# A change to a kernel

A Trainium2 kernel in Tile. Each change is traced through the code before it is run; then its result is given, and at the end why.

## The inputs

From the reference program:

~~~python
D_MODEL = 1024
BATCH = 1
SEQ = 256
DEPTH = 2
HEAD_DIM = 64
ROT_DIM = HEAD_DIM // 4
ROPE_THETA = 500000.0
BLOCK_Q = 128
NORM_EPS = 1e-6
N_EVEN = (DEPTH + 1) // 2
N_ODD = DEPTH // 2
A_HEADS = 8
A_KV_HEADS = 2
IDX_HEADS = 8
IDX_DIM = 32
IDX_ROT = IDX_DIM // 4
TOPK_MAX = 256
B_HEADS = 8
DILATED_PATTERNS = ((128, 1), (512, 4), (2048, 16))
EVEN_SPLITS = (A_HEADS * HEAD_DIM, A_KV_HEADS * HEAD_DIM, A_KV_HEADS * HEAD_DIM,
               IDX_HEADS * IDX_DIM, IDX_DIM, IDX_HEADS,
               B_HEADS * HEAD_DIM, B_HEADS * HEAD_DIM, B_HEADS * HEAD_DIM)
EVEN_IN = sum(EVEN_SPLITS)
EVEN_MIX = (A_HEADS + B_HEADS) * HEAD_DIM
C_HEADS = 8
C_NOPE = 64
C_ROPE = 32
C_V = 64
Q_LORA = 256
KV_LORA = 128
D_RNN = 512
RG_BLOCKS = 8
RG_BW = D_RNN // RG_BLOCKS
CONV_W = 4
RG_C = 8.0
ODD_SPLITS = (Q_LORA, KV_LORA, C_ROPE, D_RNN, D_RNN)
ODD_IN = sum(ODD_SPLITS)
ODD_MIX = C_HEADS * C_V + D_RNN
D_FF = 3584
N_EXPERTS = 8
TOP_K = 2
D_FF_EXPERT = 3584
~~~

The reference program's inputs, by name, type and shape:

~~~text
x: float32 [1, 256, 1024]
ev_norm_mix: float32 [1, 1024]
ev_w_in: float32 [1, 1024, 2600]
ev_w_out: float32 [1, 1024, 1024]
ev_norm_ffn: float32 [1, 1024]
ffn_w_gate: float32 [1, 1024, 3584]
ffn_w_up: float32 [1, 1024, 3584]
ffn_w_down: float32 [1, 3584, 1024]
od_norm_mix: float32 [1, 1024]
od_w_in: float32 [1, 1024, 1440]
mla_q_norm: float32 [1, 256]
mla_w_uq: float32 [1, 256, 768]
mla_kv_norm: float32 [1, 128]
mla_w_ukv: float32 [1, 128, 1024]
rg_conv_w: float32 [1, 4, 512]
rg_conv_b: float32 [1, 512]
rg_w_a: float32 [1, 8, 64, 64]
rg_b_a: float32 [1, 512]
rg_w_x: float32 [1, 8, 64, 64]
rg_b_x: float32 [1, 512]
rg_lambda: float32 [1, 512]
od_w_out: float32 [1, 1024, 1024]
od_norm_ffn: float32 [1, 1024]
moe_router: float32 [1, 1024, 8]
moe_w_gate: float32 [1, 8, 1024, 3584]
moe_w_up: float32 [1, 8, 1024, 3584]
moe_w_down: float32 [1, 8, 3584, 1024]
final_norm: float32 [1024]
~~~

## The kernel

This version passes the check below. Parts that the changes do not touch are left out, as marked.

~~~python
from contextlib import ExitStack
import numpy as np
import concourse.bass as bass
import concourse.tile as tile
from concourse import mybir
F32 = mybir.dt.float32
F32R = mybir.dt.float32r
BF16 = mybir.dt.bfloat16
I32 = mybir.dt.int32
AF = mybir.ActivationFunctionType
ALU = mybir.AluOpType
AXX = mybir.AxisListType.X
PSUM = bass.MemoryType.PSUM
P = 128
S = 256
NT = 2
D = 1024
KD = 8
FF = 3584
NC = 7
NE = 8
CAP = 128
EPS = 1e-6
NEG = -1e30
PICKED = -3e38
TOPK = 64
AHEAD = 3
# ... lines 28 to 34 stand in the diff
CE = {}
_o = 0
for _n, _w in (("ccA", 32), ("ssA", 32), ("ccI", 16), ("ssI", 16), ("cnt", 384), ("cb", 256)):
    CE[_n] = (_o, _o + _w)
    _o += _w
CE_W = _o
CB = {}
_o = 0
for _n, _w in (("idb", 128), ("tri", 128), ("mB", 256), ("low", 128), ("ones", 128)):
# ... lines 44 to 49 stand in the diff
               ("cbias", 4), ("ba", 4), ("bx", 4), ("lam", 4), ("rt", 64)):
    SV[_n] = (_o, _o + _w)
    _o += _w
SV_W = _o
def trunk(tc, I, out):
    nc = tc.nc
    ctx = ExitStack()
# ... lines 57 to 66 stand in the diff
        nc.sync.dma_start(cf, I["cf"])
        sv = glob.tile([P, SV_W], F32, name="sv")
        nc.sync.dma_start(xs[:, :, 512:1024], I["x"][1])
        nc.sync.dma_start(sv, I["sv"])
        cb = glob.tile([P, CB_W], BF16, name="cb")
        def c_f(n):
            return cf[:, CF[n][0]:CF[n][1]]
        def c_b(n):
            return cb[:, CB[n][0]:CB[n][1]]
        def c_s(n):
            return sv[:, SV[n][0]:SV[n][1]]
        idn = c_f("idn")
        sq = glob.tile([P, 512], BF16, name="sq")
        ones = glob.tile([P, P], F32, name="ones")
# ... lines 81 to 83 left out
        def pstile(w=512):
            return ps.tile([P, 512], F32, name="pst", tag="pst")[:, :w]
        def load(src, w, parts=1):
            t = rawp.tile([P, 4096], F32, name="raw", tag="raw")
            n = w // parts
            for i in range(0, w, n):
                nc.sync.dma_start(t[:, i:i + n], src[:, i:i + n])
            return t
        def behind(ins, prev):
            tc.add_manual_dep(ins.ins, prev.ins.name,
                              mybir.DependencyInfo(mybir.DependencyClass.NoSync, mybir.DependencyReason.DATA),
                              reason="order")
            return ins
        def carve(*shapes):
            t = rawp.tile([P, 4096], F32, name="raw", tag="raw")
            o, r = 0, []
            for sh in shapes:
                n = int(np.prod(sh))
                a = t[:, o:o + n]
                o += n
                names = "abcd"[:len(sh)]
                if len(sh) > 1:
                    a = a.rearrange(f"p ({' '.join(names)}) -> p {' '.join(names)}",
# ... lines 107 to 146 stand in the diff
                r = self.ready.pop(0)
                assert r[0].shape[-1] == w
                return r
        ws = Stream()
        for n, w in (("w_idx", 592), ("w_qa", 1024), ("w_kva", 1024), ("w_qb", 1024), ("w_kb", 1024), ("w_vb", 1024)):
            ws.chunk(I[n], [w] * (2 if n == "w_kva" else 4), 4 if n in ("w_idx", "w_qa") else 1)
        for n in range(2):
            ws.chunk(I["w_eo"][n], [1024] * 4)
        for c in range(NC + 1):
            if c < NC:
                ws.chunk(I["f_gu"][2 * c], [1024] * 4)
                ws.chunk(I["f_gu"][2 * c + 1], [1024] * 4)
            if c > 0:
                ws.chunk(I["f_d"][c - 1], [1024] * 4)
        ws.chunk(I["w_c"], [832] * 4)
        ws.chunk(I["w_xr"], [1024] * 4)
        ws.chunk(I["w_uqkv"], [768, 768, 1024])
# ... lines 164 to 175 stand in the diff
            for o, a, b, st, sp in group:
                ins.append(nc.tensor.matmul(o, a[0], b[0], start=st, stop=False))
                ins.append(nc.tensor.matmul(o, a[w], b[1 - w], start=False, stop=False))
            for o, a, b, st, sp in group:
                ins.append(nc.tensor.matmul(o, a[1 - w], b[w], start=False, stop=sp))
            if prev is not None:
                for i in ins:
                    behind(i, prev)
            return ins[-1]
# ... lines 185 to 204 left out
        def trans_split(src, ks, gain, H, L):
            for k0 in range(ks.start, ks.stop, 2):
                n = min(2, ks.stop - k0)
                pt = pstile().rearrange("p (k t) -> p k t", k=2)
                for k in range(n):
                    for tt in range(NT):
                        last = nc.tensor.transpose(pt[:, k, tt * P:(tt + 1) * P], src(k0 + k, tt), idn)
# ... lines 212 to 223 left out
        class Norm:
            def __init__(self, gain, pool=None, fp=None):
                self.gain, self.fp = gain, fp
                self.ss = tiny.tile([P, 2, NT], F32, name="ss", tag="ss")
                if fp is None:
                    self.H = pool.tile([P, KD, S], F32R, name="hTH", tag="hTH")
                    self.L = pool.tile([P, KD, S], F32R, name="hTL", tag="hTL")
            def half(self, n, squares=True):
                ks = range(4 * n, 4 * n + 4)
                def src(k, tt):
                    return xs[:, tt, k * P:(k + 1) * P]
                if self.fp is None:
                    last = trans_split(src, ks, self.gain, self.H, self.L)
                else:
                    for k in range(ks.start, ks.stop, 2):
                        pt = pstile().rearrange("p (k t) -> p k t", k=2)
                        for i in range(2):
                            for tt in range(NT):
                                last = nc.tensor.transpose(pt[:, i, tt * P:(tt + 1) * P], src(k + i, tt), idn)
# ... lines 243 to 249 left out
            def squares(self, n, prev=None):
                for tt in range(NT):
                    i = sumsq(xs[:, tt, n * 512:(n + 1) * 512], sq, self.ss[:, n, tt:tt + 1])
                    if prev is not None:
                        behind(i, prev)
# ... lines 255 to 316 left out
            def __init__(self, b, qT, kT, masks, va, cnt, o, pool, pairs=False):
                self.b, self.ns, self.w = b, b + 1, (b + 1) * P
                self.qT, self.kT, self.masks, self.va, self.cnt = qT, kT, masks, va, cnt
                self.o, self.pool, self.pairs = o, pool, pairs
            def scores(self):
                w = self.w
                sc = pb.tile([P, 2, 512], F32, name="pbt", tag="pbt")
# ... lines 324 to 333 left out
            def turn(self):
                self.pT = self.pool.tile([P, 2, 4, P], F32, name="pT", tag="pT")
                for st in range(self.ns):
                    tp = pstile().rearrange("p (h q) -> p h q", h=4)
                    for h in range(4):
                        nc.tensor.transpose(tp[:, h, :], self.e[:, h, st * P:(st + 1) * P], idn)
                    if self.cnt is None:
                        self.copy = nc.scalar.activation(self.pT[:, st], tp, AF.Copy)
                    else:
                        j = self.b + st
                        m = self.cnt[:, None, j * P:(j + 1) * P].to_broadcast([P, 4, P])
                        nc.vector.tensor_tensor(self.pT[:, st], tp, m, op=ALU.mult)
# ... lines 346 to 351 left out
                rc = tiny.tile([P, 4], F32, name="rc", tag="rc")
# ... lines 353 to 358 left out
        def attend(units, after, before={}):
# ... lines 360 to 371 left out
        def transposes(dst, blocks, rows=P):
# ... lines 373 to 379 left out
        hp = hs_.enter_context(tc.tile_pool(name="hp", bufs=1, reuse_waits="tile"))
        with ExitStack() as ph:
            ev = ph.enter_context(tc.tile_pool(name="ev", bufs=1, reuse_waits="tile"))
            ew = ph.enter_context(tc.tile_pool(name="ew", bufs=2, reuse_waits="tile"))
# ... lines 384 to 422 left out
                acc = ew.tile([P, S], F32, name="acc", tag="acc")
# ... lines 424 to 527 left out
        with ExitStack() as ph:
            ff = ph.enter_context(tc.tile_pool(name="ff", bufs=1, reuse_waits="tile"))
            fw = ph.enter_context(tc.tile_pool(name="fw", bufs=2, reuse_waits="tile"))
            hH, hL, rm = norm.H, norm.L, norm.rstd()
            rb = None
            y = []
            for n in range(2):
                y.append(pb.tile([P, NT, 512], F32, name=f"y{n}", tag="pbt"))
            def ff_down(c, aH, aL):
                for f in range(4):
                    wH, wL = ws.next(1024)
                    group = []
# ... lines 540 to 547 left out
            for c in range(NC):
                aH = fw.tile([P, 4, S], F32R, name="aH", tag="aH")
                aL = fw.tile([P, 4, S], F32R, name="aL", tag="aL")
                for f in range(4):
                    gu = pstile().rearrange("p (a t) -> p a t", a=2)
# ... lines 553 to 568 left out
            _, aH, aL = pend
            turned = None
            for n in range(2):
                m = slice(n * 512, (n + 1) * 512)
                for f in range(0, 4, 2):
                    wH, wL = ws.next(1024)
# ... lines 575 to 577 left out
                    for g in groups if f else [groups[0] + groups[1]]:
                        mm3(g, 1, turned)
                    if n == 1 and f == 0:
                        turned = norm.half(0)
                for tt in range(NT):
                    nc.vector.tensor_tensor(xs[:, tt, m], xs[:, tt, m], y[n][:, tt, :], op=ALU.add)
            norm.half(1)
# ... lines 585 to 590 stand in the diff
            cq, qf, kf = carve((NT, 416), (NT, 8, 96), (NT, 8, 96))
            gr, xr, cn, bdo = carve((4, S), (4, 3 + S), (NT, 384), (1024,))
            bd = bdo.rearrange("p (a j c) -> p a j c", a=2, j=4)
            nc.gpsimd.dma_start(bd, I["bd"])
            nc.gpsimd.memset(xr[:, :, 0:3], 0.0)
            hH, hL, rm = norm.H, norm.L, norm.rstd()
            def proj_ch(dst, hfs):
# ... lines 598 to 670 left out
            def gates():
                for g, dst in ((0, tr), (1, ti)):
                    for j2 in range(2):
                        pt = pstile().rearrange("p (a t) -> p a t", a=2)
                        for a in range(2):
                            j = j2 * 2 + a
                            nc.tensor.matmul(pt[:, a, :], bd[:, g, j, :], xc[:, j, :], start=True, stop=True)
                            nc.scalar.activation(dst[:, j, :], pt[:, a, :], AF.Tanh, scale=0.5,
                                                 bias=hb[:, g * 4 + j:g * 4 + j + 1])
                for j in range(4):
                    nc.scalar.activation(th[:, j, :], tr[:, j, :], AF.Tanh, scale=sp4[:, j:j + 1], bias=sp4[:, j:j + 1])
                for j in range(4):
                    nc.scalar.activation(av[:, j, :], tr[:, j, :], AF.Exp, scale=sm4[:, j:j + 1], bias=sm4[:, j:j + 1])
# ... lines 684 to 715 left out
            hnH = mo.tile([P, NT, D], F32R, name="hnH", tag="hnH")
            hnL = mo.tile([P, NT, D], F32R, name="hnL")
# ... lines 718 to 736 left out
            for a in (1, 0):
                for n in range(2):
                    for k0 in range(4 * a, 4 * a + 4, 2):
                        turned = None
                        if a == 0 and n == 1 and k0 == 2:
                            lps = pb.tile([P, 2, 512], F32, name="lps", tag="pbt")
                            turned = norm.half(0)
                        wH, wL = ws.next(1024)
                        group = []
# ... lines 746 to 751 left out
                        for g in ([group] if k0 != 2 or n == 0 else [group[0::NT], group[1::NT]]):
                            mm3(g, 1, turned)
                    if a == 0:
                        for tt in range(NT):
                            d = xs[:, tt, n * 512:(n + 1) * 512]
                            nc.vector.tensor_tensor(d, d, pts[n][tt], op=ALU.add)
            norm.half(1)
# ... lines 759 to 766 stand in the diff
            gate = mo.tile([P, NT, NE], F32, name="gate")
            den = mo.tile([P, NT], F32, name="den")
            two = mo.tile([P, NT, 8], F32, name="two")
            nc.vector.memset(two, 3.0e38)
            lg = mo.tile([P, NT, NE], F32, name="lg")
            nc.vector.tensor_copy(lg, lps[:, :, 0:NE])
            for tt in range(NT):
                nc.vector.max(top[:, tt, :], lg[:, tt, :])
            nc.vector.tensor_copy(two[:, :, 0:2], top[:, :, 0:2])
            for tt in range(NT):
# ... lines 777 to 796 stand in the diff
                nc.vector.scalar_tensor_tensor(nm, top[:, :, 0], -1.0, rm, op0=ALU.mult, op1=ALU.mult)
                for tt in range(NT):
                    r, b = rm[:, tt:tt + 1], nm[:, tt:tt + 1]
                    nc.scalar.activation(gate[:, tt, :], lg[:, tt, :], AF.Exp, bias=b, scale=r)
                    nc.scalar.activation(den[:, tt:tt + 1], top[:, tt, 1:2], AF.Exp, bias=b, scale=r)
                nc.vector.tensor_scalar(den, den, 1.0, None, op0=ALU.add)
# ... lines 803 to 898 stand in the diff
                for tt in range(NT):
                    sumsq(xs[:, tt, n * 512:(n + 1) * 512], sq, fss[:, tt, n:n + 1])
            def last_rstd():
# ... lines 902 to 965 stand in the diff
            cnt = nc.values_load(mci[0:1, 0:1], min_val=0, max_val=S)
            with tc.If(cnt > CAP):
                with tc.tile_pool(name="dr", bufs=1, space=bass.MemoryType.DRAM) as dr:
                    rd = dr.tile([NE, P, NT, 2], F32, name="rd")
                    for e in range(NE):
                        nc.sync.dma_start(rd[e], route[:, :, :, e])
                    with tc.For_i(0, NE, 1) as e:
# ... lines 973 to 997 stand in the diff
                    nc.vector.scalar_tensor_tensor(of[:, tt, c], xs[:, tt, c], fr[:, tt:tt + 1], gf[:, c],
                                                   op0=ALU.mult, op1=ALU.mult)
                    nc.sync.dma_start(out[0, tt * P:(tt + 1) * P, c], of[:, tt, c])
def _rope_table(rot):
    half = rot // 2
    inv = (1.0 / (np.float32(500000.0) ** (np.arange(half, dtype=np.float32) * np.float32(2.0 / rot)))).astype(np.float32)
    ang = (np.arange(S, dtype=np.float32)[:, None] * inv[None, :]).astype(np.float32)
# ... lines 1005 to 1008 left out
def _consts():
    import ml_dtypes
    cf = np.zeros((P, CF_W), np.float32)
    ce = np.zeros((P, CE_W), np.float32)
    cb = np.zeros((P, CB_W), np.float32)
    def put(n, v):
        if n in CF:
            cf[:, CF[n][0]:CF[n][1]] = v
        else:
            ce[:, CE[n][0]:CE[n][1]] = v
# ... lines 1019 to 1025 stand in the diff
        put("ss" + n, ss)
    d = np.arange(S)[:, None] - np.arange(S)[None, :]
    cnt = ((d >= 0) & (d <= 128)) * 1 + ((d >= 0) & (d <= 512) & (d % 4 == 0)) + ((d >= 0) & (d % 16 == 0))
    put("cnt", np.concatenate([cnt[0:P, 0:P].T, cnt[P:, 0:P].T, cnt[P:, P:].T], 1))
    tri = np.where(d[:P, :P] < 0, NEG, 0.0)
    put("cb", np.concatenate([np.zeros((P, P)), tri], 1))
    putb("idb", np.eye(P))
    putb("tri", tri)
# ... lines 1034 to 1040 stand in the diff
        k, n = w.shape
        return np.ascontiguousarray(w.reshape(k // P, P, n).transpose(1, 0, 2).reshape(P, -1))
    def ch(w):
        n = w.shape[1]
        return np.ascontiguousarray(
            w.reshape(KD, P, n // 512, 4, P).transpose(2, 1, 3, 0, 4).reshape(n // 512, P, 4096))
    def halves(w):
        return w.reshape(P, 4, 2, 512).transpose(0, 2, 1, 3).reshape(P, 4096)
    def col(v):
# ... lines 1050 to 1056 stand in the diff
    A["w_idx"] = kt(np.concatenate([qi, ki, wi], 1))
    A["w_qa"] = kt(qa.reshape(D, 8, 64)[:, perm].reshape(D, 512))
    A["w_kva"] = kt(np.concatenate([ka, va], 1))
    A["w_qb"], A["w_kb"], A["w_vb"] = kt(qb), kt(kb), kt(vb)
    wo = g["ev_w_out"][0]
    wo = np.concatenate([wo[:512].reshape(8, 64, D)[perm].reshape(512, D), wo[512:]], 0)
    A["w_eo"] = np.stack([kt(wo[:, :512]), kt(wo[:, 512:])])
    gu = np.stack([ch(g["ffn_w_gate"][0]), ch(g["ffn_w_up"][0])], 1).reshape(NC, 2, P, 2, 2, 1024)
# ... lines 1065 to 1093 left out
        A[n] = np.ascontiguousarray(
            g[k][0].reshape(NE, KD, P, NC, 512).transpose(0, 3, 2, 1, 4).reshape(NE, NC, P, 4096))
# ... lines 1096 to 1099 left out
def kernel(**inputs):
    import concourse.bacc as bacc
    from concourse.bass_utils import run_bass_kernel_spmd
    A = _layout(inputs)
    nc = bacc.Bacc("TRN2", target_bir_lowering=False, num_devices=1)
    I = {}
    arrays = {}
    for n, a in A.items():
        arrays["in_" + n] = np.ascontiguousarray(a)
        I[n] = nc.dram_tensor("in_" + n, a.shape, mybir.dt.from_np(a.dtype), kind="ExternalInput").ap()
# ... lines 1110 to 1114 left out
~~~

## The check

Each version is built for the chip and then run in the instruction-level simulator with its race detector on. The run must end, and the outputs must be finite and agree with the reference within bounds. A version can fail by a data race, a semaphore race, a deadlock, NaN or inf, wrong values, a read of memory that it has not written, or a refusal by the build. The simulator fills memory that was never written with NaN and refuses most reads of bytes that still belong to an earlier tile. Tile gives a tile its slot at its first write; tiles of one tag take their slots in the order in which the code first writes them, while other ready work may be reordered; a deadlock over slots is found when the kernel is built.

## Change 1, to the kernel above

~~~diff
--- before.py
+++ after.py
@@ -28,7 +28,7 @@
 DEBUG = {}
 CF = {}
 _o = 0
-for _n, _w in (("idn", 128), ("iota", 128), ("ccM", 64), ("ssM", 64)):
+for _n, _w in (("idn", 128), ("ccM", 64), ("ssM", 64)):
     CF[_n] = (_o, _o + _w)
     _o += _w
 CF_W = _o
@@ -44,6 +44,12 @@
     CB[_n] = (_o, _o + _w)
     _o += _w
 CB_W = _o
+CM = {}
+_o = 0
+for _n, _w in (("iota", 128), ("dG", 128), ("dS", 128), ("fold", 128)):
+    CM[_n] = (_o, _o + _w)
+    _o += _w
+CM_W = _o
 SV = {}
 _o = 0
 for _n, _w in (("g_em", 8), ("g_ef", 8), ("g_om", 8), ("g_of", 8), ("g_q", 2), ("g_kv", 1), ("cw", 16),
@@ -57,10 +63,11 @@
     with ctx:
         glob = ctx.enter_context(tc.tile_pool(name="glob", bufs=1))
         tiny = ctx.enter_context(tc.tile_pool(name="tiny", bufs=2))
-        rawp = ctx.enter_context(tc.tile_pool(name="rawp", bufs=6))
-        wp = ctx.enter_context(tc.tile_pool(name="wp", bufs=4))
         pb = ctx.enter_context(tc.tile_pool(name="pb", bufs=2, space=PSUM))
-        ps = ctx.enter_context(tc.tile_pool(name="ps", bufs=4, space=PSUM))
+        pre = ExitStack()
+        rawp = pre.enter_context(tc.tile_pool(name="rawp", bufs=6))
+        wp = pre.enter_context(tc.tile_pool(name="wp", bufs=4))
+        ps = pre.enter_context(tc.tile_pool(name="ps", bufs=4, space=PSUM))
         xs = glob.tile([P, NT, D], F32, name="xs")
         cf = glob.tile([P, CF_W], F32, name="cf")
         nc.sync.dma_start(xs[:, :, 0:512], I["x"][0])
@@ -107,40 +114,26 @@
                                     **{names[i]: sh[i] for i in range(1, len(sh))})
                 r.append(a)
             return r
-        def split(src, w, after=None):
+        def split(src, w):
             h = wp.tile([P, 1024], F32R, name="wH", tag="wH")
             l = wp.tile([P, 1024], F32R, name="wL", tag="wL")
-            i = (nc.scalar.activation(h[:, :w], src, AF.Copy),
-                 nc.vector.tensor_tensor(l[:, :w], src, h[:, :w].bitcast(F32), op=ALU.subtract))
-            if after is not None:
-                for a, b in zip(i, after):
-                    behind(a, b)
+            nc.scalar.activation(h[:, :w], src, AF.Copy)
+            nc.vector.tensor_tensor(l[:, :w], src, h[:, :w].bitcast(F32), op=ALU.subtract)
             return h[:, :w], l[:, :w]
-        class Direct:
-            def chunk(self, src, widths):
-                self.raw, self.at = load(src, sum(widths)), 0
-            def next(self, w):
-                self.at += w
-                return split(self.raw[:, self.at - w:self.at], w)
         class Stream:
             def __init__(self):
                 self.plan, self.ready, self.made = [], [], 0
-                self.spare = None
-            def chunk(self, src, widths, parts=1, spare=False, after=None):
+            def chunk(self, src, widths, parts=1):
                 o = 0
                 for w in widths:
-                    self.plan.append((src if o == 0 else None, sum(widths), o, w, parts, spare, after if o > 0 else None))
+                    self.plan.append((src if o == 0 else None, sum(widths), o, w, parts))
                     o += w
             def fill(self):
                 while len(self.ready) <= AHEAD and self.made < len(self.plan):
-                    src, total, o, n, parts, spare, after = self.plan[self.made]
+                    src, total, o, n, parts = self.plan[self.made]
                     if src is not None:
-                        self.raw = self.spare(src) if spare else load(src, total, parts)
-                    if spare:
-                        piece = self.raw[o // 2048][:, o % 2048:o % 2048 + n]
-                    else:
-                        piece = self.raw[:, o:o + n]
-                    self.ready.append(split(piece, n, after))
+                        self.raw = load(src, total, parts)
+                    self.ready.append(split(self.raw[:, o:o + n], n))
                     self.made += 1
             def next(self, w):
                 self.fill()
@@ -164,12 +157,6 @@
         ws.chunk(I["w_gr"], [1024] * 4)
         for n in range(2):
             ws.chunk(I["w_oo"][n], [1024] * 4)
-        for j in range(NE * NC):
-            q = 2 if j == NE * NC - 1 else 1
-            ws.chunk(I["m_g"][j // NC, j % NC], [1024] * 4)
-            ws.chunk(I["m_u"][j // NC, j % NC], [1024] * 4, q, spare=j == 2)
-            if j > 0:
-                ws.chunk(I["m_d"][(j - 1) // NC, (j - 1) % NC], [1024] * 4, q)
         later = tc.keep_in_program_order
         def mm3(group, w, prev=None):
             ins = []
@@ -585,6 +572,8 @@
             if "ff" in DEBUG:
                 nc.sync.dma_start(DEBUG["ff"].rearrange("t p d -> p t d"), xs)
         mo = ctx.enter_context(tc.tile_pool(name="mo", bufs=1, side="right", reuse_waits="tile"))
+        cm = mo.tile([P, CM_W], F32, name="cm")
+        nc.gpsimd.dma_start(cm, I["cm"])
         with ExitStack() as ph:
             od = ph.enter_context(tc.tile_pool(name="od", bufs=1, reuse_waits="tile"))
             ow = ph.enter_context(tc.tile_pool(name="ow", bufs=2, reuse_waits="tile"))
@@ -759,8 +748,47 @@
             if "od" in DEBUG:
                 nc.sync.dma_start(DEBUG["od"].rearrange("t p d -> p t d"), xs)
         hs_.close()
+        pre.close()
         with ExitStack() as ph:
-            mw = ph.enter_context(tc.tile_pool(name="mw", bufs=2, reuse_waits="tile"))
+            mraw = ph.enter_context(tc.tile_pool(name="mraw", bufs=8, reuse_waits="tile"))
+            wide = ph.enter_context(tc.tile_pool(name="wide", bufs=3, reuse_waits="tile"))
+            mw = ph.enter_context(tc.tile_pool(name="mw", bufs=1, reuse_waits="tile"))
+            pa = ph.enter_context(tc.tile_pool(name="pa", bufs=2, space=PSUM, reuse_waits="tile"))
+            def bank(tag="A", w=512):
+                return pa.tile([P, 512], F32, name=f"b{tag}", tag=tag)[:, :w]
+            class Pieces:
+                def __init__(self, plan):
+                    self.plan, self.ready, self.made = plan, [], 0
+                def fill(self, n=3):
+                    while len(self.ready) < n and self.made < len(self.plan):
+                        src, w, parts = self.plan[self.made]
+                        self.made += 1
+                        raw = mraw.tile([P, 2048], F32, name="mraw", tag="mraw")
+                        q = w // parts
+                        for i in range(0, w, q):
+                            nc.sync.dma_start(raw[:, i:i + q], src[:, i:i + q])
+                        h = wide.tile([P, 2048], F32R, name="wH", tag="wH")
+                        l = wide.tile([P, 2048], F32R, name="wL", tag="wL")
+                        nc.scalar.activation(h[:, :w], raw[:, :w], AF.Copy)
+                        nc.vector.tensor_tensor(l[:, :w], raw[:, :w], h[:, :w].bitcast(F32), op=ALU.subtract)
+                        self.ready.append((h[:, :w], l[:, :w]))
+                def take(self, n):
+                    self.fill(n)
+                    r, self.ready = self.ready[:n], self.ready[n:]
+                    return r
+            def chunk(src):
+                return [(src[:, 0:2048], 2048, 1), (src[:, 2048:4096], 2048, 1)]
+            steps = [(p + i, c) for p in range(0, NE, 2) for c in range(NC) for i in range(2)]
+            plan = []
+            for s in range(len(steps) + 1):
+                if s < len(steps):
+                    plan += chunk(I["m_g"][steps[s]])
+                if s >= 2:
+                    plan += chunk(I["m_d"][steps[s - 2]])
+                if s < len(steps):
+                    plan += chunk(I["m_u"][steps[s]])
+            plan += [(I["m_dl"][:, i:i + 1024], 1024, 1) for i in range(0, 4096, 1024)]
+            ws = Pieces(plan)
             top = mo.tile([P, NT, 8], F32, name="top")
             wk = mo.tile([P, NT, NE], F32, name="wk")
             sel = mo.tile([P, NT, NE], BF16, name="sel")
@@ -777,20 +805,24 @@
                 nc.vector.match_replace(out=wk[:, tt, :], in_to_replace=two[:, tt, :], in_values=lg[:, tt, :],
                                         imm_value=PICKED)
             nc.vector.tensor_tensor(sel, wk, lg, op=ALU.not_equal)
+            pt = bank(w=NE)
+            for tt in range(NT):
+                nc.tensor.matmul(pt, c_b("ones"), sel[:, tt, :], start=tt == 0, stop=tt == 1)
+            few = mo.tile([P, NE], F32, name="few")
+            nc.vector.tensor_scalar(few, pt, float(CAP // 2), None, op0=ALU.is_le)
+            fewi = mo.tile([P, NE], I32, name="fewi")
+            nc.vector.tensor_copy(fewi, few)
+            mc = mo.tile([P, 1], F32, name="mc")
+            nc.vector.tensor_reduce(mc, pt, axis=AXX, op=ALU.max)
+            mci = mo.tile([P, 1], I32, name="mci")
+            nc.vector.tensor_copy(mci, mc)
             posp = mo.tile([P, NT, NE], F32, name="posp")
             for tt in range(NT):
-                pt = pstile(NE)
+                pt = bank("T", NE)
                 nc.tensor.matmul(pt, c_b("low"), sel[:, tt, :], start=True, stop=tt == 0)
                 if tt == 1:
                     nc.tensor.matmul(pt, c_b("ones"), sel[:, 0, :], start=False, stop=True)
                 nc.vector.scalar_tensor_tensor(posp[:, tt, :], pt, 1.0, sel[:, tt, :], op0=ALU.add, op1=ALU.mult)
-            pt = pstile(NE)
-            for tt in range(NT):
-                nc.tensor.matmul(pt, c_b("ones"), sel[:, tt, :], start=tt == 0, stop=tt == 1)
-            mc = mo.tile([P, 1], F32, name="mc")
-            nc.vector.tensor_reduce(mc, pt, axis=AXX, op=ALU.max)
-            mci = mo.tile([P, 1], I32, name="mci")
-            nc.vector.tensor_copy(mci, mc)
             nm = mo.tile([P, NT], F32, name="nm")
             rm = norm.rstd()
             def gates():
@@ -803,96 +835,138 @@
                 nc.vector.reciprocal(den, den)
                 nc.vector.tensor_tensor(gate, gate, sel, op=ALU.mult)
                 nc.vector.tensor_tensor(gate, gate, den[:, :, None].to_broadcast([P, NT, NE]), op=ALU.mult)
-            def onehot(pos, n=2):
-                Se = mw.tile([P, NT, 2, P], F32R, name="Se", tag="Se")
-                for tt in range(NT):
-                    for i in range(n):
-                        nc.vector.tensor_scalar(Se[:, tt, i, :], c_f("iota"), pos[:, tt, i:i + 1], None, op0=ALU.is_equal)
-                return Se[:, :, 0:n, :]
-            def gather(out_, Se, n=2, first=False):
-                xH = mw.tile([P, KD, 2, P], F32R, name="xH", tag="xH")
-                xL = mw.tile([P, KD, 2, P], F32R, name="xL", tag="xL")
-                ST = mw.tile([P, 2, NT, P], F32R, name="ST", tag="ST")
-                rs = tiny.tile([P, 2], F32, name="rs", tag="rc")
-                out_.extend((xH[:, :, i, :], xL[:, :, i, :], ST[:, i], rs[:, i:i + 1]) for i in range(n))
-                for src, dst in ((hnH, xH), (hnL, xL)):
+            def c_m(n):
+                return cm[:, CM[n][0]:CM[n][1]]
+            def onehots(pos, n, e=None):
+                Sg = mw.tile([P, NT, 2, P], F32R, name="Sg", tag="Sg")
+                Ss = mw.tile([P, NT, 2, P], F32R, name="Ss", tag="Ss")
+                io = mw.tile([P, 2, P], F32, name="io", tag="io")
+                for i in range(n):
+                    for a, (d, S_) in enumerate((("dG", Sg), ("dS", Ss))):
+                        at = c_m("iota")
+                        if e is not None:
+                            at = io[:, a, :]
+                            nc.vector.scalar_tensor_tensor(at, c_m(d), few[:, e + i:e + i + 1], c_m("iota"),
+                                                           op0=ALU.mult, op1=ALU.add)
+                        for tt in range(NT):
+                            nc.vector.tensor_scalar(S_[:, tt, i, :], at, pos[:, tt, i:i + 1], None, op0=ALU.is_equal)
+                return Sg[:, :, 0:n, :], Ss[:, :, 0:n, :]
+            def gather(out_, Sg, Ss, n=2, first=False):
+                X = mw.tile([P, KD, 2, 2, P], F32R, name="X", tag="X", bufs=2)
+                ST = mw.tile([P, 2, NT, P], F32R, name="ST", tag="ST", bufs=2)
+                rs = mw.tile([P, 2], F32, name="rs", tag="rs", bufs=2)
+                out_.extend((X[:, :, i], ST[:, i], rs[:, i:i + 1]) for i in range(n))
+                for h, src in enumerate((hnH, hnL)):
                     for k0 in range(0, KD, 2):
-                        pt = pstile().rearrange("p (k i j) -> p k i j", k=2, i=2)[:, :, 0:n, :]
+                        pt = bank("T" if first and k0 % 4 else "A").rearrange("p (k i j) -> p k i j", k=2, i=2)[:, :, 0:n, :]
                         for k in range(2):
                             c = slice((k0 + k) * P, (k0 + k + 1) * P)
                             for tt in range(NT):
-                                nc.tensor.matmul(pt[:, k], src[:, tt, c], Se[:, tt], start=tt == 0, stop=tt == 1)
-                        if first and dst is xL:
-                            nc.vector.tensor_copy(dst[:, k0:k0 + 2, 0:n, :], pt)
+                                nc.tensor.matmul(pt[:, k], src[:, tt, c], Sg[:, tt], start=tt == 0, stop=tt == 1)
+                        yield
+                        if first and h:
+                            nc.vector.tensor_copy(X[:, k0:k0 + 2, 0:n, h, :], pt)
                         else:
-                            nc.scalar.activation(dst[:, k0:k0 + 2, 0:n, :], pt, AF.Copy)
+                            nc.scalar.activation(X[:, k0:k0 + 2, 0:n, h, :], pt, AF.Copy)
                         yield
-                pt = pstile().rearrange("p (i a t) -> p i a t", i=2, a=2)
+                pt = bank().rearrange("p (i a t) -> p i a t", i=2, a=2)
                 for i in range(n):
                     for tt in range(NT):
-                        nc.tensor.transpose(pt[:, i, tt, :], Se[:, tt, i, :].bitcast(F32), idn)
+                        nc.tensor.transpose(pt[:, i, tt, :], Ss[:, tt, i, :].bitcast(F32), idn)
+                yield
                 nc.scalar.activation(ST[:, 0:n], pt[:, 0:n], AF.Copy)
-                pt = pstile(2)
+                yield
+                pt = bank(w=2)
                 for i in range(n):
                     for tt in range(NT):
-                        nc.tensor.matmul(pt[:, i:i + 1], Se[:, tt, i, :].bitcast(F32), rm[:, tt:tt + 1],
+                        nc.tensor.matmul(pt[:, i:i + 1], Ss[:, tt, i, :].bitcast(F32), rm[:, tt:tt + 1],
                                          start=tt == 0, stop=tt == 1)
+                yield
                 nc.vector.tensor_copy(rs[:, 0:n], pt[:, 0:n])
                 yield
-            def ffn_in(ws, xH, xL, rs, between=None):
-                gu = []
-                for i in range(2):
-                    if gu and between is not None:
-                        between()
-                    pt = pstile()
-                    for k0 in range(0, KD, 2):
-                        wH, wL = ws.next(1024)
-                        mm3([(pt, (xH[:, k0 + i, :], xL[:, k0 + i, :]),
-                              (wH[:, i * 512:(i + 1) * 512], wL[:, i * 512:(i + 1) * 512]),
-                              k0 + i == 0, k0 + i == KD - 1) for i in range(2)], 1)
-                    gu.append(pt)
-                h = mw.tile([P, 512], F32, name="h", tag="h")
-                nc.scalar.activation(h, gu[0], AF.Silu, scale=rs)
-                nc.vector.scalar_tensor_tensor(h, gu[1], rs, h, op0=ALU.mult, op1=ALU.mult)
-                return h
-            def flip(h, tags=("aH", "aL")):
-                tp = pstile().rearrange("p (f j) -> p f j", f=4)
-                for f in range(4):
-                    i = nc.tensor.transpose(tp[:, f, :], h[:, f * P:(f + 1) * P], idn)
-                aH = mw.tile([P, 4, P], F32R, name="aH", tag=tags[0], bufs=1 if tags[0] == "aH" else 2)
-                aL = mw.tile([P, 4, P], F32R, name="aL", tag=tags[1], bufs=1 if tags[1] == "aL" else 2)
-                i = (i, nc.scalar.activation(aH, tp, AF.Copy),
-                     nc.vector.tensor_tensor(aL, tp, aH.bitcast(F32), op=ALU.subtract))
-                return aH, aL, i
-            def ffn_out(ws, aH, aL, _, y, first, last, prev=None):
-                for f in range(4):
-                    wH, wL = ws.next(1024)
-                    mm3([(y[n], (aH[:, f, :], aL[:, f, :]),
-                          (wH[:, n * 512:(n + 1) * 512], wL[:, n * 512:(n + 1) * 512]),
-                          first and f == 0, last and f == 3) for n in range(2)], 1, prev if f > 1 else None)
-            def acc(apart=False):
-                if apart:
-                    return [pb.tile([P, 2, 512], F32, name="y", tag="pbt")[:, 0, :] for _ in range(2)]
+            def both(x):
+                return x.rearrange("p h j -> p (h j)")[:, 0:2 * P:2]
+            def products(group, few_):
+                for o, x, b, st, sp in group:
+                    if few_:
+                        nc.tensor.matmul(o, both(x), b[0], start=st, stop=False)
+                    else:
+                        nc.tensor.matmul(o, x[:, 0], b[0], start=st, stop=False)
+                        nc.tensor.matmul(o, x[:, 1], b[0], start=False, stop=False)
+                for o, x, b, st, sp in group:
+                    nc.tensor.matmul(o, both(x) if few_ else x[:, 0], b[1], start=False, stop=sp)
+            def arms(reg, fn):
+                if reg is None:
+                    fn(False)
+                else:
+                    for k in tc.Switch({mybir.EngineType.PE: reg}, 2):
+                        fn(k == 1)
+            def part(w, i):
+                return tuple(x[:, i * 512:(i + 1) * 512] for x in w)
+            def ffn_in(reg, ws, X):
+                pt = bank()
+                ps_ = ws.take(2)
+                def fn(few_):
+                    for j, w in enumerate(ps_):
+                        products([(pt, X[:, 4 * j + k], part(w, k), j + k == 0, j == 1 and k == 3) for k in range(4)], few_)
+                arms(reg, fn)
+                ws.fill()
+                return pt
+            def scaled(pt, rs, tag):
+                r = mw.tile([P, 512], F32, name=tag, tag=tag)
+                nc.scalar.activation(r, pt, AF.Copy, scale=rs)
+                return r
+            def turn(reg, gu):
+                tps = [bank("T").rearrange("p (f j) -> p f j", f=4) for _ in gu]
+                def fn(few_):
+                    for tp, x in zip(tps, gu):
+                        for f in range(4):
+                            c = slice(f * P, (f + 1) * P)
+                            if few_:
+                                nc.tensor.matmul(tp[:, f, :], x[:, c], c_m("fold"), start=True, stop=True)
+                            else:
+                                nc.tensor.transpose(tp[:, f, :], x[:, c], idn)
+                arms(reg, fn)
+                return tps
+            def activate(tps):
+                s = mw.tile([P, 4, P], F32, name="s", tag="s")
+                nc.scalar.activation(s, tps[0], AF.Silu)
+                nc.vector.tensor_tensor(s, s, tps[1], op=ALU.mult)
+                a = mw.tile([P, 4, 2, P], F32R, name="a", tag="a", bufs=2)
+                nc.scalar.activation(a[:, :, 0, :], s, AF.Copy)
+                nc.vector.tensor_tensor(a[:, :, 1, :], s, a[:, :, 0, :].bitcast(F32), op=ALU.subtract)
+                return a
+            def ffn_out(reg, ws, a, y, first, last):
+                ps_ = ws.take(2)
+                def fn(few_):
+                    for j, w in enumerate(ps_):
+                        products([(y[n], a[:, 2 * j + f], part(w, 2 * f + n), first and j + f == 0,
+                                   last and j + f == 2) for f in range(2) for n in range(2)], few_)
+                arms(reg, fn)
+            def acc():
                 y = pb.tile([P, 2, 512], F32, name="y", tag="pbt")
                 return [y[:, 0, :], y[:, 1, :]]
             def y_split(y, ns=(0, 1), yy=None):
                 if yy is None:
-                    yy = rawp.tile([P, 4, 1024], F32R, name="yy", tag="raw")
+                    yy = mraw.tile([P, 2, 1024], F32R, name="yy", tag="mraw")
                 yH, yL = (yy[:, i, :].rearrange("p (n c) -> p n c", n=2) for i in range(2))
                 for n in ns:
                     nc.scalar.activation(yH[:, n, :], y[n], AF.Copy)
                     nc.vector.tensor_tensor(yL[:, n, :], y[n], yH[:, n, :].bitcast(F32), op=ALU.subtract)
                 return yH, yL
-            def combine(yH, yL, gcol, ST, ns=(0, 1), prev=None):
+            def combine(yH, yL, gcol, ST, ns=(0, 1), tags="A"):
                 for n in ns:
                     for tt in range(NT):
-                        pt = pstile()
-                        i = nc.tensor.matmul(pt, ST[:, tt, :], yH[:, n, :], start=True, stop=False)
-                        if prev is not None:
-                            behind(i, prev)
+                        pt = bank(tags[(2 * n + tt) % len(tags)])
+                        nc.tensor.matmul(pt, ST[:, tt, :], yH[:, n, :], start=True, stop=False)
                         nc.tensor.matmul(pt, ST[:, tt, :], yL[:, n, :], start=False, stop=True)
+                        yield
                         d = xs[:, tt, n * 512:(n + 1) * 512]
                         nc.vector.scalar_tensor_tensor(d, pt, gcol[:, tt, :], d, op0=ALU.mult, op1=ALU.add)
+                        yield
+            def run(steps_):
+                for _ in steps_:
+                    pass
             fss = mo.tile([P, NT, 2], F32, name="fss")
             fr = mo.tile([P, NT], F32, name="fr")
             def squares(n):
@@ -902,64 +976,80 @@
                 t = tiny.tile([P, NT], F32, name="sst", tag="sst")
                 nc.vector.tensor_tensor(t, fss[:, :, 0], fss[:, :, 1], op=ALU.add)
                 nc.vector.tensor_copy(fr, rsqrt_mean(t, NT, D))
-            def spare(src):
-                r = [mw.tile([P, 2048], F32, name=f"w{t}", tag=t) for t in ("xH", "xL")]
-                for i in range(2):
-                    nc.sync.dma_start(r[i], src[:, i * 2048:(i + 1) * 2048])
-                return r
-            ws.spare = spare
-            cur = []
-            Se = onehot(posp[:, :, 0:2])
-            steps_ = gather(cur, Se, first=True)
-            for _ in range(KD):
-                next(steps_)
-            steps = [(e, c) for e in range(NE) for c in range(NC)]
-            done = prev = turned = None
-            for e, c in steps:
-                act = {}
-                def between():
-                    if done is not None:
-                        combine(*done)
-                    if prev is not None:
-                        act["a"] = flip(prev[0])
-                    next(steps_, None)
-                    next(steps_, None)
-                    if e == 0 and c == 1:
-                        gates()
-                if c == 0:
-                    xH, xL, ST, rs = cur.pop(0)
-                h = ffn_in(ws, xH, xL, rs, between)
-                if (e, c) == steps[-1]:
-                    gf = mw.tile([P, D], F32, name="gf", tag="xL")
-                    nc.gpsimd.dma_start(gf, I["g_f"].to_broadcast([P, D]))
-                    aH, aL, (turned, *after) = flip(h, ("xH", "xL"))
-                    ws.chunk(I["m_dl"], [1024] * 4, 4, after=after)
-                done = None
-                if prev is not None:
-                    _, pe_, pc, py, pST = prev
-                    ffn_out(ws, *act["a"], py, pc == 0, pc == NC - 1, turned)
-                    if pc == NC - 1:
-                        done = (*y_split(py), gate[:, :, pe_:pe_ + 1], pST)
-                if c == 0:
-                    y = acc(e == NE - 1)
-                if e + 1 < NE and e % 2 == 1 and c == 0:
-                    steps_ = gather(cur, onehot(posp[:, :, e + 1:e + 3]))
-                prev = (h, e, c, y, ST)
-            yy = None
-            for n in range(2):
-                for f in range(0, 4, 2):
-                    wH, wL = ws.next(1024)
-                    i = mm3([(y[n], (aH[:, f + i, :], aL[:, f + i, :]),
-                          (wH[:, i * 512:(i + 1) * 512], wL[:, i * 512:(i + 1) * 512]), False, f + i == 3)
-                         for i in range(2)], 1)
-                if n == 0:
-                    yy = rawp.tile([P, 4, 1024], F32R, name="yy", tag="raw")
-                    part = y_split(y, (0,), yy)
-            y_split(y, (1,), yy)
-            for n in range(2):
-                combine(*part, gate[:, :, NE - 1:NE], ST, (n,), i)
-                squares(n)
-            last_rstd()
+            regs = [nc.tensor.value_load(fewi[0:1, e:e + 1], min_val=0, max_val=1) for e in range(NE)]
+            gf = mw.tile([P, D], F32, name="gf", tag="gf")
+            nc.gpsimd.dma_start(gf, I["g_f"].to_broadcast([P, D]))
+            with tc.manual_schedule(engines={mybir.EngineType.PE, mybir.EngineType.DVE, mybir.EngineType.Activation}):
+                cur = []
+                ws.fill(1)
+                run(gather(cur, *onehots(posp[:, :, 0:2], 2, 0), first=True))
+                ws.fill()
+                jobs = []
+                def job():
+                    if not jobs:
+                        return None
+                    try:
+                        next(jobs[0])
+                        return jobs[0]
+                    except StopIteration:
+                        jobs.pop(0)
+                        return job()
+                y, kept, held = {}, {}, {}
+                n_steps = len(steps)
+                for s in range(n_steps + 1):
+                    if s < n_steps:
+                        e, c = steps[s]
+                        if c == 0:
+                            kept[e] = cur.pop(0)
+                        X, ST, rs = kept[e]
+                        pt = ffn_in(regs[e], ws, X)
+                        if s == 0:
+                            gates()
+                        g = scaled(pt, rs, "g")
+                    if s >= 1:
+                        tps = turn(regs[steps[s - 1][0]], held.pop(s - 1))
+                    j1 = job()
+                    if j1 is not None:
+                        next(j1)
+                    j2 = None
+                    if s >= 2:
+                        e2, c2 = steps[s - 2]
+                        if c2 == 0:
+                            y[e2] = acc()
+                        ffn_out(regs[e2], ws, held.pop(("a", s - 2)), y[e2], c2 == 0, c2 == NC - 1)
+                        if len(jobs) > 1:
+                            j2 = job()
+                        ws.fill()
+                    if s >= 1:
+                        held["a", s - 1] = activate(tps)
+                    if j2 is not None:
+                        next(j2)
+                    if s >= 2 and c2 == NC - 1:
+                        jobs.append(combine(*y_split(y[e2]), gate[:, :, e2:e2 + 1], kept[e2][1]))
+                    if s < n_steps:
+                        pt = ffn_in(regs[e], ws, X)
+                        held[s] = (g, scaled(pt, rs, "u"))
+                        if e % 2 == 1 and c == 0 and e + 1 < NE:
+                            jobs.append(gather(cur, *onehots(posp[:, :, e + 1:e + 3], 2, e + 1)))
+                for j in jobs:
+                    run(j)
+                a, yy = held.pop(("a", n_steps - 1)), None
+                e = NE - 1
+                for n in range(2):
+                    ps_ = ws.take(2)
+                    def fn(few_):
+                        for j, w in enumerate(ps_):
+                            products([(y[e][n], a[:, 2 * j + f], part(w, f), False, j + f == 2) for f in range(2)], few_)
+                    arms(regs[e], fn)
+                    ws.fill()
+                    if n == 0:
+                        yy = mraw.tile([P, 2, 1024], F32R, name="yy", tag="mraw")
+                        part_ = y_split(y[e], (0,), yy)
+                y_split(y[e], (1,), yy)
+                for n in range(2):
+                    run(combine(*part_, gate[:, :, e:e + 1], kept[e][1], (n,), "AT"))
+                    squares(n)
+                last_rstd()
             route = mo.tile([P, NT, 2, NE], F32, name="route")
             nc.vector.tensor_scalar(route[:, :, 0, :], posp, -float(CAP), None, op0=ALU.add)
             nc.vector.tensor_copy(route[:, :, 1, :], gate)
@@ -973,25 +1063,20 @@
                         re = tiny.tile([P, NT, 2], F32, name="re", tag="mx")
                         nc.sync.dma_start(re, rd[bass.ds(e, 1)].rearrange("a p t g -> (a p) t g"))
                         def w(n, c):
-                            return I[n][bass.ds(e, 1), c].rearrange("a p n -> (a p) n")
+                            return chunk(I[n][bass.ds(e, 1), c].rearrange("a p n -> (a p) n"))
                         got = []
-                        for _ in gather(got, onehot(re[:, :, 0:1], 1), 1):
-                            pass
-                        (xH, xL, ST, rs), = got
+                        run(gather(got, *onehots(re[:, :, 0:1], 1), 1))
+                        (X, ST, rs), = got
                         y = acc()
                         for c in range(NC):
-                            dw = Direct()
-                            def take():
-                                dw.chunk(w("m_u", c), [1024] * 4)
-                            dw.chunk(w("m_g", c), [1024] * 4)
-                            h = ffn_in(dw, xH, xL, rs, take)
-                            dw.chunk(w("m_d", c), [1024] * 4)
-                            ffn_out(dw, *flip(h), y, c == 0, c == NC - 1)
-                        combine(*y_split(y), re[:, :, 1:2], ST)
+                            dw = Pieces(w("m_g", c) + w("m_u", c) + w("m_d", c))
+                            gu = [scaled(ffn_in(None, dw, X), rs, t) for t in ("g", "u")]
+                            ffn_out(None, dw, activate(turn(None, gu)), y, c == 0, c == NC - 1)
+                        run(combine(*y_split(y), re[:, :, 1:2], ST))
                     for n in range(2):
                         squares(n)
                     last_rstd()
-            of, = carve((NT, D))
+            of = mraw.tile([P, NT, D], F32, name="of", tag="mraw")
             for tt in range(NT):
                 for n in range(2):
                     c = slice(n * 512, (n + 1) * 512)
@@ -1019,7 +1104,11 @@
     def putb(n, v):
         cb[:, CB[n][0]:CB[n][1]] = v
     put("idn", np.eye(P))
-    put("iota", np.arange(1, P + 1)[None, :])
+    cm = np.zeros((P, CM_W), np.float32)
+    j = np.arange(P)
+    for n, v in (("iota", j + 1), ("dG", j // 2 - j), ("dS", j % 64 - j)):
+        cm[:, CM[n][0]:CM[n][1]] = v[None, :]
+    cm[:, CM["fold"][0]:CM["fold"][1]] = (j % 64)[:, None] == (j // 2)[None, :]
     for n, rot in (("A", 16), ("I", 8), ("M", 32)):
         cc, ss = _rope_table(rot)
         put("cc" + n, cc)
@@ -1034,7 +1123,7 @@
     putb("mB", np.where(cnt[P:] > 0, 0.0, NEG))
     putb("low", (np.arange(P)[:, None] < np.arange(P)[None, :]))
     putb("ones", 1.0)
-    return cf, ce, cb.astype(ml_dtypes.bfloat16)
+    return cf, ce, cm, cb.astype(ml_dtypes.bfloat16)
 def _layout(inp):
     g = {k: np.asarray(v) for k, v in inp.items()}
     def kt(w):
@@ -1050,7 +1139,7 @@
         return v.reshape(-1, P).T
     A = {}
     A["x"] = g["x"].reshape(NT, P, 2, 512).transpose(2, 1, 0, 3)
-    A["cf"], A["ce"], A["cb"] = _consts()
+    A["cf"], A["ce"], A["cm"], A["cb"] = _consts()
     w = g["ev_w_in"][0]
     qa, ka, va, qi, ki, wi, qb, kb, vb = np.split(w, np.cumsum([512, 128, 128, 256, 32, 8, 512, 512]), axis=1)
     perm = [0, 4, 1, 5, 2, 6, 3, 7]
~~~

### Trace

1. The hunks, in order.
 - `CF` drops `iota`; a new `CM` holds `iota`, `dG`, `dS`, `fold` (512 columns).
 - `rawp`, `wp`, `ps` move into an ExitStack `pre`, closed before the MoE phase.
 - `split`, `Stream` lose `after`/`spare`; the MoE chunks leave `ws`.
 - `cm` [128, 512] F32 in `mo`, loaded on the gpsimd queue.
 - New pools: `mraw` (8 slots), `wide` (3), `pa` (PSUM tags A and T, 2 each); `mw` goes from 2 to 1; new class `Pieces`, new `plan`.
 - Routing: `few`, `fewi`, `mc`, `mci` come from one earlier count.
 - `onehots`, `gather`, `products`, `arms`, `ffn_in`, `turn`, `activate`, `ffn_out`, `combine` are new or rewritten; combine becomes a generator, as gather already was, and both now have two yields per item.
 - The main loop runs pairs of experts under `manual_schedule`, with a `jobs` queue.
 - The overflow branch, `of`, the constants and `_layout` follow.

2. PSUM space. `pb` has 2 slots of `[P, 2, 512]`, which is 4 banks. `pa` has two tags with 2 one-bank slots, 4 banks. The total is 8 of the 8 banks that the Trainium skill's PSUM page gives. `ps` is gone by then, and `lps` lives in `pb`, so `lg` may still copy it. Closed.

3. SBUF in the MoE phase, in bytes per partition.
 - `mraw` 8·8192 = 65536. `wide` 3·2·8192 = 49152.
 - `mw`: Sg 2048, Ss 2048, io 1024, X 2·16384, ST 2·2048, g, u and s 6144, a 2·4096, gf 4096: 60416 plus small `rs`.
 - `mo`: hnH and hnL 16384, cm 2048, about 1 KiB of small tiles. Visible `glob`: xs 8192, cf 1024, cb 1536, sq 1024, ones 512, sv about 0.5 KiB.
 The sum is about 207400 against about 208 KiB. Some `glob` and `tiny` lines are left out, so the total stays open but shows no excess.

4. Is the folded arithmetic right when `few` is 1? `dG` makes the gather index j//2+1, so columns 2t and 2t+1 both hold token t. `both(x)` takes every second of 256 columns: rows 0–63 are the high parts and 64–127 the low parts of tokens 0–63. `fold` is 1 where j%64 == m//2, so `turn` adds rows t and t+64 and writes each token twice again, as `both(a)` needs. `dS` gives j%64+1, so `rs` and `ST` serve both row halves and `combine` sums them. With `few` 0, `io` equals `iota`. Unselected tokens have position 0, which matches none. Closed.

5. Does the plan match the consumption? Plan at step s: g(s), d(s-2), u(s). The loop calls `ffn_in`, `ffn_out` for s-2, then `ffn_in`. At s = 56 the plan has only d(54), and `ffn_out` uses it. The last expert's down weights are the four `m_dl` pieces, taken two per n. `wide`: 3 ready, `take(2)` leaves 1, and the refill of 2 follows the matmuls that read the taken slots. Closed.

6. Does tag `g`, with one slot, deadlock? At step s, `g = scaled(pt, rs, "g")` precedes `turn(... held.pop(s - 1))`, which reads g(s-1). The write is on ACT and the read on PE. PE needs only g(s-1), u(s-1) and T banks for that turn, none of which waits for g(s). If each engine keeps its own order there is no cycle. Whether `manual_schedule` orders across engines is not printed, so this stays a possibility only.

7. The banks held by jobs. `job()` advances to the yield after the matmul, and `next(j1)` evicts. j2 stays open only over `ws.fill()` and `activate`, which take no A bank. Two A slots suffice.

8. When does a gather finish, against its first consumer? A gather has 2·4 = 8 items for X, a ninth for ST, and a tenth whose evacuation is `nc.vector.tensor_copy(rs[:, 0:n], pt[:, 0:n])`. A combine has 2·2 = 4 items. Step index of (p+i, c) is 7p + 2c + i.
 First queued gather (experts 2, 3): `jobs.append` at the end of s = 1. One item per step while `len(jobs)` is 1: item k at s = k+1, the tenth at s = 11. Expert 2 begins at s = 14. This one is in time.

9. The second gather (experts 4, 5).
 - Expert 0's last step is 12, so its combine c0 is appended at s = 14. Jobs were empty at s = 12 to 14.
 - s = 15: j1 does c0 item 1; `len(jobs) > 1` is false, so no j2. Then c1 is appended, and step 15 is (3, 0), so the gather G is appended.
 - s = 16: c0 items 2 and 3. s = 17: c0 item 4, then j2 meets StopIteration, pops c0 and does c1 item 1.
 - s = 18: c1 items 2 and 3. s = 19: c1 item 4, then j2 pops c1 and does G item 1.
 - s = 20: the queue is [G], so only j1 runs: G item 2. From here item k falls at s = 18 + k.
 X is complete with item 8 at s = 26, ST with item 9 at s = 27, and `rs` with item 10 at s = 28.

10. Step 28 is (4, 0). Its order of code: `kept[e] = cur.pop(0)`, `ffn_in(regs[e], ws, X)`, `g = scaled(pt, rs, "g")`, `turn`, and only then `j1 = job()` and `next(j1)`. `cur` holds the entry already, because `out_.extend` runs on the generator's first `next`. So `pop` succeeds and nothing forces the gather to finish. X is written. `scaled` issues `nc.scalar.activation(r, pt, AF.Copy, scale=rs)`, whose `rs` column has no write before it in the code: the only writer is item 10, later in the same step.

11. Could something else have written that `rs`? It is a fresh `mw.tile([P, 2], ..., tag="rs", bufs=2)` for this gather. The tile for pair 0 used the first slot and pair 2 the second, so this third tile would take the slot of pair 0's tile. Its bytes are either not assigned yet, since a slot comes with the first write, or still another tile's. Tile derives dependencies from traced accesses in program order, so a later write cannot feed an earlier read. `len(jobs) > 1` was checked at each step in step 9; no extra item appears between 20 and 27. The suspicion holds.

12. The remaining places. In the `If` branch, `run(gather(...))` completes before use. `Sg`/`Ss` are rewritten by `onehots` at s = 29 on entry of (5, 0), after G item 10 at s = 28, so that is in order. The next pair repeats the pattern of step 9 shifted by 14: (6, 0) at s = 42 also reads `rs` before its write.

13. Weighing. The read of `rs` for expert 4 before any write is fixed by the Python order and does not depend on timing. The `g` slot and the space total are only possible faults. Handling at build time could present the same fault as an unplaceable slot, but its nature is a read of a tile not yet written. The forecast is a read of memory that was never written or still belongs to an earlier `rs` tile.

Verdict before the run: it reads memory that it has not written, or goes out of bounds (chance of passing: 7 in 100).

### Result

The version read memory that it had not written, or went out of bounds.

~~~text
RuntimeError: Attempt to read data for sbuf tensor rs_8797 (id: 1045) accessed memory that's potentially conflicting with
  - rs_4979 (line 857, 
~~~

## Trying a fix

Steps 9 to 11 found it: `rs_8797` is most likely the third `rs` tile, in the slot of `rs_4979`, "line 857", where the message is cut. A repair must finish the gather before each pair's first `scaled`, including step 12's (6, 0); a drain before `cur.pop(0)` covers both.

~~~diff
--- before.py
+++ after.py
@@ -1001,4 +1001,7 @@
                         e, c = steps[s]
                         if c == 0:
+                            if e % 2 == 0:
+                                for j in jobs:
+                                    run(j)
                             kept[e] = cur.pop(0)
                         X, ST, rs = kept[e]
~~~

At s = 28 and s = 42 the queue holds one gather with only its `rs` item left, so the drain writes `rs` before `scaled` reads it. At s = 0 and 14 the queue is empty. The spent generator is popped by `job()`. The drained item borrows one A bank and evicts it before `ffn_in` takes its own, so no bank stays held. A fault later than s = 28 could still be hidden, but the traced slot lifetimes show none. Chance of passing: 83 in 100.

The patched version passed the check.

The run confirms that draining the queue before `cur.pop(0)` closes the read, for expert 4 and for the repeat at (6, 0); no chip ran the patched version. The patch cures the fault. It gives up the place of one `rs` item, matmul and copy, behind `turn` in each of the two steps. The loop would also run any other queued job there, but by the count none is queued. The try's "must finish the gather" is too strict: `rs` has to be written before `scaled`, while `ST` is first read by the combine, many steps later.

## Why change 1 failed

The rule comes from the code and the message: a later write cannot supply an earlier read, and `cur.pop(0)` does not object to an unfinished gather, because `out_.extend` ran on the first `next`.

Before the change the combines stood outside the queue. `between` gave the gather two `next` calls a step over the six steps that followed its creation at (e, 0), twelve for its nine yields, so `rs` was written before the next expert began.

A chip would be harmed (not run): step 28's `g` would be scaled by whatever the slot holds. `u` is scaled after the write.

The trace in hindsight. Steps 9 to 11 decided it and hold on a recount; step 12's shift by 14 holds too, since at s = 42 the unpatched code again reads before item 10. Two details are wrong, without effect on the verdict. Step 12 puts the `onehots` call on entry of (5, 0); it stands at the end of that step. Step 5 calls the `m_dl` pieces the last expert's down weights; they serve only that expert's last step, 55, and its earlier steps take `m_d`.

Step 3 rested on left-out `glob` and `tiny` lines; the run passed allocation and reached a read, so space did not refuse it. Step 6's cycle over tag `g` rested on the unprinted order across engines. The patched version keeps that tag and its lines and passed, so no such deadlock arises there. Step 11 placed the third `rs` tile in pair 0's slot; the message confirms an earlier `rs` tile but does not say which pair's.

To carry over. When a generator spread over loop steps fills tiles for a later step, count its items per step behind everything queued ahead of it, and check for each tile that its writes come before the first read of what they write, in code order; here `rs` failed that. That the tile handle can already be popped proves nothing.
